# A change to a kernel

A Trainium2 kernel in Tile. Each change is traced through the code before it is run; then its result is given, and at the end why.

## The inputs

From the reference program:

~~~python
D_MODEL = 1024
BATCH = 1
SEQ = 256
DEPTH = 2
GRID_W = 64
CTX_LEN = 256
EPS = 1e-6
ROPE_THETA = 10000.0
ROT_DIM = 32
Q_BLOCK = 128
DA_HEADS = 6
DA_DIM = ROT_DIM
DA_VDIM = 2 * DA_DIM
DA_W = DA_HEADS * DA_VDIM
MLA_HEADS = 6
MLA_Q_RANK = 256
MLA_KV_RANK = 128
MLA_NOPE = 64
MLA_ROPE = ROT_DIM
MLA_VDIM = 64
MLA_W = MLA_HEADS * MLA_VDIM
HG_HEADS = 4
HG_KDIM = 128
HG_VDIM = 64
HG_CHUNK = 64
HG_KW = HG_HEADS * HG_KDIM
HG_VW = HG_HEADS * HG_VDIM
FORGET_FLOOR = 1e-30
D_MIX = DA_W + MLA_W + HG_VW
D_IN = 3 * DA_W + MLA_Q_RANK + MLA_KV_RANK + MLA_ROPE + 3 * HG_KW + 2 * HG_VW
D_FF = 4 * D_MODEL
N_MOD = 6
kernel_name = 'hybrid_parallel_group_dit_block'
_drawn_inputs = setup_inputs
def setup_inputs(seed: int = 0) -> dict:
    key = jax.random.key(seed)
    ks = jax.random.split(key, 24)
    f32 = jnp.float32
    def nrm(k, shape, scale):
        return jax.random.normal(k, shape, f32) * scale
    return {
        'x': nrm(ks[0], (BATCH, SEQ, D_MODEL), 1.0),
        'c': nrm(ks[1], (BATCH, D_MODEL), 1.0),
        'ctx': nrm(ks[2], (BATCH, CTX_LEN, D_MODEL), 1.0),
        'c_ctx': nrm(ks[3], (D_MODEL,), 1.0),
        'w_mod': nrm(ks[4], (DEPTH, D_MODEL, N_MOD * D_MODEL), 0.5 * D_MODEL ** -0.5),
        'b_mod': nrm(ks[5], (DEPTH, N_MOD * D_MODEL), 0.01),
        'g_mix': 1.0 + nrm(ks[6], (DEPTH, D_MODEL), 0.05),
        'g_mlp': 1.0 + nrm(ks[7], (DEPTH, D_MODEL), 0.05),
        'w_in': nrm(ks[8], (DEPTH, D_MODEL, D_IN), D_MODEL ** -0.5),
        'w_out': nrm(ks[9], (DEPTH, D_MIX, D_MODEL), D_MIX ** -0.5),
        'da_lambda': nrm(ks[10], (DEPTH, 4, DA_DIM), 0.1),
        'da_subln_g': 1.0 + nrm(ks[11], (DEPTH, DA_VDIM), 0.05),
        'mla_g_cq': 1.0 + nrm(ks[12], (DEPTH, MLA_Q_RANK), 0.05),
        'mla_g_ckv': 1.0 + nrm(ks[13], (DEPTH, MLA_KV_RANK), 0.05),
        'mla_w_uq': nrm(ks[14], (DEPTH, MLA_Q_RANK, MLA_HEADS * (MLA_NOPE + MLA_ROPE)), MLA_Q_RANK ** -0.5),
        'mla_w_ukv': nrm(ks[15], (DEPTH, MLA_KV_RANK, MLA_HEADS * (MLA_NOPE + MLA_VDIM)), MLA_KV_RANK ** -0.5),
        'hg_lower_bounds': 1.0 + nrm(ks[16], (2, DEPTH, HG_KW), 0.1),
        'hg_norm_g': 1.0 + nrm(ks[17], (DEPTH, HG_VDIM), 0.05),
        'w_ff1': nrm(ks[18], (DEPTH, D_MODEL, D_FF), D_MODEL ** -0.5),
        'w_ff2': nrm(ks[19], (DEPTH, D_FF, D_MODEL), D_FF ** -0.5),
        'g_final': 1.0 + nrm(ks[20], (D_MODEL,), 0.05),
    }
def setup_inputs(seed=0):
    import zlib
    import numpy as np
    out = dict(_drawn_inputs(seed))
    spreads = {}
    factors = {'g_mix': 3.174,
     'da_lambda': 5.566,
     'da_subln_g': 5.664,
     'mla_g_cq': 8.0,
     'mla_g_ckv': 8.0,
     'hg_lower_bounds': 8.0,
     'hg_norm_g': 8.0}
    for name, (base, spread) in spreads.items():
        noise = np.random.default_rng([zlib.crc32(name.encode()), seed]).standard_normal(out[name].shape)
        drawn = base * np.exp(spread * noise) if base else spread * noise
        out[name] = jnp.asarray(drawn.astype(out[name].dtype))
    for name, factor in factors.items():
        out[name] = (out[name] * factor).astype(out[name].dtype)
    return out
~~~

## The kernel

This version passes the check below. Parts that the changes do not touch are left out, as marked.

~~~python
import math
from contextlib import ExitStack
import numpy as np
import concourse.bass as bass
from concourse import mybir
from concourse._compat import with_exitstack
F32 = mybir.dt.float32
F32R = mybir.dt.float32r
I32 = mybir.dt.int32
U8 = mybir.dt.uint8
AF = mybir.ActivationFunctionType
ALU = mybir.AluOpType
AX = mybir.AxisListType
DM = 1024
NTOK = 512
KT = 8
DEPTH = 2
EPS = 1e-6
MAGIC = float(0x5F3759DF)
C_DAQ, C_DAK, C_DAV, C_CQ, C_CKV, C_KR, C_HQ, C_HZF, C_HZB, C_HV = (
    0, 384, 768, 1152, 1408, 1536, 1568, 2080, 2592, 3104)
def mix(t, m, base, nblk, two):
    p = t.ap[0]
    return bass.AP(t.tensor, t.offset + base, [[p[0], p[1]], [2 * m, nblk], [two, 2], [1, m]])
def mixT(t, m, base, nblk, two):
    p = t.ap[0]
    return bass.AP(t.tensor, t.offset + base, [[p[0], p[1]], [2 * m, nblk], [two, 2], [0, m]])
@with_exitstack
def net(ctx: ExitStack, tc, x, c, cx, c_ctx, w_mod, b_mod, g_mix, g_mlp, w_in, w_out, da_lambda, da_subln_g,
# ... lines 30 to 32 left out
    V, S, G, PE = nc.vector, nc.scalar, nc.gpsimd, nc.tensor
    const = ctx.enter_context(tc.tile_pool(name="const", bufs=1))
# ... lines 35 to 37 left out
    def psum(tag, shape=(128, 512)):
        return pp.tile(list(shape), F32, tag=tag, name=tag, bufs={"mm": 4, "sc": 2, "tp": 2}[tag])
    ident = const.tile([128, 128], F32, name="ident")
# ... lines 41 to 45 left out
    masks = const.tile([128, 5, 128], U8, name="masks")
# ... lines 47 to 59 left out
    ghg = const.tile([128, DEPTH, 64], F32, name="ghg")
    S.dma_start(out=csb[:, 0, :], in_=c[0].rearrange("(p k) -> p k", k=KT))
    S.dma_start(out=csb[:, 1, :], in_=c_ctx.rearrange("(p k) -> p k", k=KT))
    S.dma_start(out=ident, in_=k_ident)
    V.memset(scm, 0.0)
    V.memset(vec2, 0.0)
    S.dma_start(out=vec1[0:96, :], in_=b_mod.rearrange("l (i p) -> (l i) p", p=128))
    S.dma_start(out=vec1[96:112, :], in_=g_mix.rearrange("l (i p) -> (l i) p", p=128))
    S.dma_start(out=vec1[112:128, :], in_=g_mlp.rearrange("l (i p) -> (l i) p", p=128))
    S.dma_start(out=vec2[0:8, :], in_=g_final.rearrange("(i p) -> i p", p=128))
    S.dma_start(out=vec2[8:24, :], in_=hg_lb.rearrange("a l (i p) -> (a l i) p", p=128))
    S.dma_start(out=vec2[24:28, :], in_=g_cq.rearrange("l (i p) -> (l i) p", p=128))
    S.dma_start(out=vec2[28:30, :], in_=g_ckv)
# ... lines 73 to 76 left out
    S.activation(out=csg, in_=csb, func=AF.Sigmoid)
    V.tensor_mul(out=scm[:, :, 0:2].rearrange("p k r -> p r k"), in0=csg, in1=csb)
# ... lines 79 to 82 left out
    def wunit(W, r0, nk, c0, ncol, extra=None):
# ... lines 84 to 92 left out
        S.copy(out=wh, in_=raw)
        V.tensor_sub(out=wl, in0=raw, in1=wh.bitcast(F32))
        return wh, wl
    def mm3(ps, lh, ll, rh, rl, start, stop):
        PE.matmul(ps, lh, rh, start=start, stop=False)
        PE.matmul(ps, lh, rl, start=False, stop=False)
        PE.matmul(ps, ll, rh, start=False, stop=stop)
    def lin_fm(W, r0, c0, ncol, nk, rhs, T, evac):
        per = min(nk, 1024 // ncol)
        nt = ncol // 128
        pss = [psum("mm") for _ in range(nt)]
        for k0 in range(0, nk, per):
            wh, wl = wunit(W, r0 + k0 * 128, per, c0, ncol)
            for i in range(nt):
                for k in range(per):
                    a, b = rhs(k0 + k)
                    cs = slice(128 * i, 128 * i + 128)
                    mm3(pss[i][:, 0:T], wh[:, k, cs], wl[:, k, cs], a, b, k0 + k == 0, k0 + k == nk - 1)
                if k0 + per == nk:
                    evac(i, pss[i][:, 0:T])
            yield
    def lin_tm(W, c0, ncol, extra, lhs, tiles, evac, nsel):
        n = ncol + (extra[1] if extra else 0)
        pss = {t: psum("mm") for t in tiles}
        for k0 in range(0, KT, 2):
            wh, wl = wunit(W, k0 * 128, 2, c0, ncol, extra)
            for t in tiles:
                w = nsel(t) if nsel else n
                for k in range(2):
                    a, b = lhs(k0 + k, t)
                    ps = pss[t][:, 0:w]
                    st, sp = k0 + k == 0, k0 + k == KT - 1
                    PE.matmul(ps, a, wh[:, k, 0:w], start=st, stop=False)
                    PE.matmul(ps, a, wl[:, k, 0:w], start=False, stop=False)
                    PE.matmul(ps, b, wh[:, k, 0:w], start=False, stop=sp)
                if k0 == KT - 2:
                    evac(t, pss[t])
            yield
    def rstd_small(ss, n, dim, tagp="rs"):
        mh = ap_.tile([128, 8], F32, tag="rs_m", name="rs_m", bufs=2)[:, 0:n]
        nh = ap_.tile([128, 8], F32, tag="rs_n", name="rs_n", bufs=2)[:, 0:n]
        y = ap_.tile([128, 8], F32, tag=tagp, name=tagp, bufs=4)[:, 0:n]
        t = ap_.tile([128, 8], F32, tag="rs_t", name="rs_t", bufs=2)[:, 0:n]
        V.tensor_scalar(out=mh, in0=ss, scalar1=1.0 / dim, scalar2=EPS, op0=ALU.mult, op1=ALU.add)
        V.tensor_scalar(out=y.bitcast(I32), in0=mh.bitcast(I32), scalar1=1, scalar2=None, op0=ALU.logical_shift_right)
        V.tensor_scalar(out=y.bitcast(I32), in0=y.bitcast(I32), scalar1=-1.0, scalar2=MAGIC, op0=ALU.mult, op1=ALU.add)
        V.tensor_scalar(out=nh, in0=mh, scalar1=-0.5, scalar2=None, op0=ALU.mult)
        for _ in range(3):
            V.tensor_mul(out=t, in0=y, in1=y)
            V.tensor_mul(out=t, in0=t, in1=nh)
            V.scalar_tensor_tensor(out=y, in0=t, scalar=1.5, in1=y, op0=ALU.add, op1=ALU.mult)
        return y
# ... lines 145 to 150 left out
        ps = psum("tp")
# ... lines 152 to 155 left out
    def sq_update(k, T0):
        T = NTOK - T0
# ... lines 158 to 165 left out
    def big_tile(nm):
        return wp.tile([128, KT, NTOK], F32R, tag="h", name=nm, bufs=2)
    def norm_mod(l, which, T0):
        T = NTOK - T0
        nt = T // 128
        ss = stats(acc_state["a"], nt)
# ... lines 172 to 177 left out
        for k in range(KT):
            t = ap_.tile([128, 512], F32, tag="ntmp", name="nt", bufs=2)
            V.tensor_mul(out=t[:, 0:T], in0=bc[:, 0:T], in1=xT[:, k, T0:])
            for r, a, b in streams:
                S.activation(out=t[:, a - T0:b - T0], in_=t[:, a - T0:b - T0], func=AF.Identity,
                             scale=Gm[l][:, which, r, k:k + 1], bias=modT[l][:, r, sh0 + k:sh0 + k + 1])
# ... lines 184 to 188 left out
    def mod_group(l, g):
        started.append(1)
        ps = psum("mm")
        for k in range(KT):
            for hf in range(2):
                raw = raw_tile()
                c0 = g * 2048 + hf * 1024
# ... lines 196 to 202 left out
        V.tensor_copy(out=sb, in_=ps)
        tp = psum("tp")
# ... lines 205 to 219 left out
    def drain(g):
        for _ in g:
            pass
    g0 = mod_group(0, 0)
    for t in range(4):
# ... lines 225 to 227 left out
        for hf in range(2):
            tp = psum("sc")
# ... lines 230 to 238 left out
    tp = psum("tp")
    PE.transpose(tp[:, 0:128], vec1, ident)
    V.tensor_copy(out=vT1, in_=tp[:, 0:128])
    tp = psum("tp")
    PE.transpose(tp[:, 0:32], vec2, ident[0:32, 0:32])
    V.tensor_copy(out=vT2, in_=tp[:, 0:32])
    drain(g0)
    for tl, src in ((rot, k_rot), (cosT, k_cos), (sinT, k_sin), (krc, k_krc), (krs, k_krs)):
        S.dma_start(out=tl, in_=src)
    maskf = raw_tile()[:, 0:640].rearrange("p (m t) -> p m t", m=5)
    S.dma_start(out=maskf, in_=k_mask)
# ... lines 250 to 253 left out
    lv = lamv.rearrange("p l (a b) d -> p l a b d", b=2)
    V.tensor_mul(out=lp, in0=lv[:, :, :, 0, :], in1=lv[:, :, :, 1, :])
    V.tensor_reduce(out=ls, in_=lp, axis=AX.X, op=ALU.add)
    S.activation(out=ls, in_=ls, func=AF.Exp)
    V.tensor_sub(out=neglam, in0=ls[:, :, 1], in1=ls[:, :, 0])
    lam_init = [0.8 - 0.6 * math.exp(-0.3 * l) for l in range(DEPTH)]
    for l in range(DEPTH):
        V.tensor_scalar(out=neglam[:, l:l + 1], in0=neglam[:, l:l + 1], scalar1=-lam_init[l], scalar2=None, op0=ALU.add)
        V.tensor_scalar(out=gsub[:, l, :], in0=gsub[:, l, :], scalar1=1.0 - lam_init[l], scalar2=None, op0=ALU.mult)
    lbt = const.tile([128, 2, 2, 4], F32, name="lbt")
    lbm = const.tile([128, 2, 4], F32, name="lbm")
    lb1 = const.tile([128, 2, 4], F32, name="lb1")
    oml = const.tile([128, 2, 4], F32, name="oml")
    lbv = vT2[:, 8:24].rearrange("p (a l h) -> p a l h", a=2, l=2)
    V.tensor_max(out=lbm, in0=lbv[:, :, 0, :], in1=lbv[:, :, 1, :])
    for l in range(2):
        V.tensor_sub(out=lbt[:, :, l, :], in0=lbv[:, :, l, :], in1=lbm)
    S.activation(out=lbt, in_=lbt, func=AF.Exp)
    V.tensor_add(out=lbm, in0=lbt[:, :, 0, :], in1=lbt[:, :, 1, :])
    V.reciprocal(out=lbm, in_=lbm)
    for l in range(2):
        V.tensor_mul(out=lbt[:, :, l, :], in0=lbt[:, :, l, :], in1=lbm)
    V.tensor_add(out=lb1, in0=lbt[:, :, 0, :], in1=lbt[:, :, 1, :])
    V.tensor_sub(out=lb1, in0=lb1, in1=lbt[:, :, 0, :])
    V.tensor_scalar(out=oml, in0=lb1, scalar1=-1.0, scalar2=1.0, op0=ALU.mult, op1=ALU.add)
    sctx.close()
    def fill(n=1):
        while n > 0 and fillers:
            try:
                next(fillers[0])
                n -= 1
            except StopIteration:
                fillers.pop(0)
    def fill_end():
        if fillers and started:
            while started and fillers:
                fill(1)
    def fill_all():
        while fillers:
            fill(1)
    def layer(l):
        last = l == DEPTH - 1
        T0q = 256 if last else 0
        Tq = NTOK - T0q
# ... lines 298 to 312 stand in the diff
                return True
# ... lines 314 to 323 stand in the diff
            S.copy(out=dav[:, t, :], in_=ps[:, 0:384])
            if t < 2:
                V.tensor_copy(out=krt[:, t, :], in_=ps[:, 384:416])
            else:
                i = t - 2
                ks = dap.tile([128, 32], F32, tag="ks", name="ks", bufs=2)
# ... lines 330 to 332 left out
                t2 = dap.tile([128, 2, 2, 8], F32, tag="kt2", name="kt2", bufs=2)
# ... lines 334 to 337 left out
        def rope_evac(dst, ps, n):
            if n > 256:
                S.copy(out=dst[:, 0:n - 256], in_=ps[:, 0:n - 256])
            xr = dap.tile([128, 256], F32, tag="rx", name="rx", bufs=1)
            S.copy(out=xr, in_=ps[:, n - 256:n])
            rp = psum("tp")
            PE.matmul(rp[:, 0:256], rot, xr, start=True, stop=True)
            V.tensor_mul(out=dst[:, n - 256:n], in0=rp[:, 0:256], in1=sinT)
# ... lines 346 to 352 stand in the diff
                PE.transpose(tp[:, 128 * j:128 * j + 128], P[:, 128 * j:128 * j + 128], ident)
            PT = pool.tile([128, 512], F32, tag="PT", name="PT", bufs=2)
# ... lines 355 to 372 stand in the diff
                        j = 32 * (2 * h + cc)
                        ps = psum("mm")
                        PE.matmul(ps[:, 0:W], qT[j:j + 32, q0:q0 + 128], kT[j:j + 32, 0:W], start=True, stop=True)
                        V.tensor_reduce(out=mx[:, cc:cc + 1], in_=ps[:, 0:W], axis=AX.X, op=ALU.max)
# ... lines 377 to 383 stand in the diff
                    V.reciprocal(out=rc, in_=sm)
                    V.scalar_tensor_tensor(out=cf, in0=sm[:, 0:1], scalar=rc[:, 1:2], in1=neglam[:, l:l + 1],
# ... lines 386 to 392 stand in the diff
                        PE.matmul(op[:, 0:64], PT[:, 128 * j:128 * j + 128], dav[:, j, 64 * hd:64 * hd + 64],
# ... lines 394 to 601 stand in the diff
                k = k0 + i
                for r, a, b in streams:
                    V.scalar_tensor_tensor(out=xT[:, k, a:b], in0=ps[:, a - T0q:b - T0q],
                                           scalar=modT[l][:, r, gofs + k:gofs + k + 1], in1=xT[:, k, a:b],
                                           op0=ALU.mult, op1=ALU.add)
                if sq:
# ... lines 608 to 629 stand in the diff
            return a, b
        uqh, uql = split(None, [128, 2, 576], "uq")
        for i in range(2):
            raw = raw_tile()[:, 0:576]
            nc.sync.dma_start(out=raw, in_=w_uq[l, 128 * i:128 * i + 128, :])
            S.copy(out=uqh[:, i, :], in_=raw)
            V.tensor_sub(out=uql[:, i, :], in0=raw, in1=uqh[:, i, :].bitcast(F32))
        ukh, ukl = split(None, [128, 768], "uk")
        raw = raw_tile()[:, 0:768]
# ... lines 639 to 644 stand in the diff
        ss = stats(sq, 4)
        r = rstd_small(ss, 4, 128)
        bc = psum("sc")
        rows_to_bcast(bc, r, range(4))
        V.scalar_tensor_tensor(out=ckv, in0=bc, scalar=vT2[:, 28 + l:29 + l], in1=ckv, op0=ALU.mult, op1=ALU.mult)
        ckh, ckl = split(None, [128, 512], "ck")
        S.copy(out=ckh, in_=ckv)
        V.tensor_sub(out=ckl, in0=ckv, in1=ckh.bitcast(F32))
        S.activation(out=sq2[:, 0:Tq], in_=cq[:, 0, 0:Tq], func=AF.Square)
        sq3 = mp.tile([128, 512], F32, tag="msq", name="msq", bufs=2)
        S.activation(out=sq3[:, 0:Tq], in_=cq[:, 1, 0:Tq], func=AF.Square)
        V.tensor_add(out=sq3[:, 0:Tq], in0=sq3[:, 0:Tq], in1=sq2[:, 0:Tq])
        ss = stats(sq3, nq)
        r = rstd_small(ss, nq, 256)
        rq = mp.tile([128, 4], F32, name="rq")
        V.tensor_scalar(out=rq[:, 0:nq], in0=r, scalar1=96 ** -0.5, scalar2=None, op0=ALU.mult)
        cqh, cql = split(None, [128, 2, 512], "cq")
        for i in range(2):
            gcol = vT2[:, 24 + 2 * l + i:25 + 2 * l + i]
# ... lines 664 to 669 stand in the diff
        for t in range(4):
            ps = psum("mm")
            ts = slice(128 * t, 128 * t + 128)
            pv = ps[:, 0:384].rearrange("p (h e) -> p h e", h=6)
            PE.matmul(pv, ckh[:, ts], uvh, start=True, stop=False)
            PE.matmul(pv, ckh[:, ts], uvl, start=False, stop=False)
            PE.matmul(pv, ckl[:, ts], uvh, start=False, stop=True)
            S.copy(out=mv[:, t, :], in_=ps[:, 0:384])
        kp = psum("sc")
# ... lines 679 to 684 left out
        def mla_head(hd):
# ... lines 686 to 690 left out
            cs = slice(96 * hd, 96 * hd + 96)
# ... lines 692 to 703 left out
        def mla_pair(p):
            o = mp.tile([128, nq, 2, 64], F32, tag="om", name="om", bufs=2)
            for h in range(2):
                hd = 2 * p + h
                kb, qb = mla_head(hd)
                yield
                for qi, qt in enumerate(qtiles):
                    nk = 2 if qt < 2 else 4
                    W = 128 * nk
                    q0 = 128 * qt - T0q
                    mx = mp.tile([128, 3], F32, tag="mmx", name="mmx", bufs=4)
                    ps = psum("sc")
                    PE.matmul(ps[:, 0:W], qb[:, q0:q0 + 128], kb[:, 0:W], start=True, stop=True)
# ... lines 717 to 723 stand in the diff
                    V.reciprocal(out=rr, in_=mx[:, 2:3])
                    tp = psum("tp")
                    for j in range(nk):
                        PE.transpose(tp[:, 128 * j:128 * j + 128], pt[:, 128 * j:128 * j + 128], ident)
                    PT = mp.tile([128, 512], F32, tag="mPT", name="mPT", bufs=2)
                    V.tensor_copy(out=PT[:, 0:W], in_=tp[:, 0:W])
                    op = psum("tp")
                    for j in range(nk):
                        PE.matmul(op[:, 0:64], PT[:, 128 * j:128 * j + 128], mv[:, j, 64 * hd:64 * hd + 64],
                                  start=(j == 0), stop=(j == nk - 1))
                    S.activation(out=o[:, qi, h, :], in_=op[:, 0:64], func=AF.Copy, scale=rr)
# ... lines 735 to 753 stand in the diff
            for grp in range(2):
                hid = {}
                def ev_ff(j0):
                    def ev(i, ps):
                        a = fp.tile([128, 512], F32R, tag="fa", name="fa", bufs=16)
                        b = fp.tile([128, 512], F32R, tag="fb", name="fb", bufs=16)
                        t = ap_.tile([128, 512], F32, tag="ntmp", name="fr", bufs=2)
                        S.activation(out=t[:, 0:Tq], in_=ps, func=AF.Relu)
                        V.tensor_mul(out=t[:, 0:Tq], in0=t[:, 0:Tq], in1=t[:, 0:Tq])
                        S.copy(out=a[:, 0:Tq], in_=t[:, 0:Tq])
                        V.tensor_sub(out=b[:, 0:Tq], in0=t[:, 0:Tq], in1=a[:, 0:Tq].bitcast(F32))
                        hid[j0 + i] = (a, b)
                    return ev
                for cc in range(8):
                    drain(lin_fm(w_ff1[l], 0, 2048 * grp + 256 * cc, 256, KT, rhs_h, Tq, ev_ff(2 * cc)))
                rhs_f = lambda k: (hid[k][0][:, 0:Tq], hid[k][1][:, 0:Tq])
                for cc in range(4):
                    drain(lin_fm(w_ff2[l], 2048 * grp, 256 * cc, 256, 16, rhs_f, Tq, ev_res(40, 2 * cc, grp == 1)))
# ... lines 772 to 776 left out
    ss = stats(acc_state["a"], 2)
    r = rstd_small(ss, 2, DM)
    for k in range(KT):
        S.activation(out=xT[:, k, 256:], in_=xT[:, k, 256:], func=AF.Copy, scale=vT2[:, k:k + 1])
    for t in range(2):
        ob = raw_tile()
        for hf in range(2):
            tp = psum("sc")
# ... lines 785 to 789 left out
def constants():
# ... lines 791 to 808 left out
    masks = [((s // (2 * m) == t // (2 * m)) & (s // m != t // m)) for m in (1, 2, 4, 8)]
# ... lines 810 to 822 left out
def kernel(**inputs):
# ... lines 824 to 831 left out
    for name in _INS + list(consts):
        a = _np.ascontiguousarray(inputs[name] if name in inputs else consts[name])
        arrays[f"in_{name}_dram"] = a
        args.append(nc.dram_tensor(f"in_{name}_dram", a.shape, _mybir.dt.from_np(a.dtype), kind="ExternalInput").ap())
    for i, (shape, dtype) in enumerate(_OUTS):
        dt = _mybir.dt.from_np(_np.dtype(dtype))
        args.append(nc.dram_tensor(f"out_{i}_dram", shape, dt, kind="ExternalOutput").ap())
# ... lines 839 to 843 left out
~~~

## The check

Each version is built for the chip and then run in the instruction-level simulator with its race detector on. The run must end, and the outputs must be finite and agree with the reference within bounds. A version can fail by a data race, a semaphore race, a deadlock, NaN or inf, wrong values, a read of memory that it has not written, or a refusal by the build. The simulator fills memory that was never written with NaN and refuses most reads of bytes that still belong to an earlier tile. Tile gives a tile its slot at its first write; tiles of one tag take their slots in the order in which the code first writes them, while other ready work may be reordered; a deadlock over slots is found when the kernel is built. The race detector takes semaphore waits and drains, with what follows from them, as order. Queue order serves between TensorE's matmuls and transposes, except in the row-tile case below; on another engine it does not order a compute instruction's write after an earlier compute instruction's read, whatever the distance. It also counts as data races, when nothing orders them, two engines on one PSUM bank and 32-partition quadrant, reads included; two matmuls from different row tiles of one tiling mode into one bank and quadrant; and two Pool instructions in which different Q7 cores both read or both write the same 16 partitions, the cores being counted from each operand's start partition. A wait on an engine's compute instruction covers its earlier compute instructions. Most reads of SBUF or PSUM bytes last written under another tensor's name are refused, padding included.

## Change 1, to the kernel above

~~~diff
--- before.py
+++ after.py
@@ -298,15 +298,14 @@
         qtiles = [2, 3] if last else [0, 1, 2, 3]
         nq = len(qtiles)
         Wi = w_in[l]
-        lctx, hctx, dctx, tctx = ExitStack(), ExitStack(), ExitStack(), ExitStack()
+        lctx, hctx = ExitStack(), ExitStack()
         lp_ = lctx.enter_context(tc.tile_pool(name=f"ly{l}", bufs=1))
+        dap = lctx.enter_context(tc.tile_pool(name=f"da{l}", bufs=1))
         hp = hctx.enter_context(tc.tile_pool(name=f"hg{l}", bufs=1))
-        dap = dctx.enter_context(tc.tile_pool(name=f"da{l}", bufs=1))
         hh, hl = norm_mod(l, 0, 0)
         rhs_all = lambda k: (hh[:, k, :], hl[:, k, :])
         rhs_q = lambda k: (hh[:, k, T0q:], hl[:, k, T0q:])
         lhs_t = lambda k, t: (hh[:, k, 128 * t:128 * t + 128], hl[:, k, 128 * t:128 * t + 128])
-        bgq = []
         def step(g):
             try:
                 next(g)
@@ -314,10 +313,165 @@
             except StopIteration:
                 return False
         hg_live = [True]
-        def bg(n):
+        def pump(gs, n):
             for _ in range(n):
-                while bgq and not step(bgq[0]):
-                    bgq.pop(0)
+                while gs and not step(gs[0]):
+                    gs.pop(0)
+        Fg = [hp.tile([128, 2, 2, 2, 2, 128], F32, name=f"Fg{g}") for g in range(2)]
+        KE = [hp.tile([128, 2, 2, 2, 2, 128], F32, name=f"KE{g}") for g in range(2)]
+        hq = [hp.tile([128, 2, 2, 2, 128], F32, name=f"hq{g}") for g in range(2)]
+        hv = hp.tile([128, 4, 256], F32, name="hv")
+        gt = hp.tile([128, 4, 256], F32, name="gt")
+        obuf = lp_.tile([128, 4, 256], F32, name="obuf")
+        prs = [1] if last else [0, 1]
+        def ev_z(d, g):
+            def ev(i, ps):
+                h = 2 * g + i
+                pv = ps.rearrange("p (r c t) -> p r c t", r=2, c=2)
+                fo = Fg[g][:, :, d, :, i, :]
+                ko = KE[g][:, :, d, :, i, :]
+                S.activation(out=fo, in_=pv, func=AF.Sigmoid)
+                S.activation(out=ko, in_=pv, func=AF.Sigmoid, scale=-1.0)
+                if l:
+                    V.tensor_scalar(out=fo, in0=fo, scalar1=oml[:, d, h:h + 1], scalar2=lb1[:, d, h:h + 1],
+                                    op0=ALU.mult, op1=ALU.add)
+                    V.tensor_scalar(out=ko, in0=ko, scalar1=oml[:, d, h:h + 1], scalar2=None, op0=ALU.mult)
+                V.tensor_scalar(out=fo, in0=fo, scalar1=1e-30, scalar2=None, op0=ALU.max)
+            return ev
+        def ev_hq(g):
+            def ev(i, ps):
+                S.copy(out=hq[g][:, prs[0]:, :, i, :], in_=ps.rearrange("p (r c t) -> p r c t", c=2, t=128))
+            return ev
+        def ev_hv(t, ps):
+            S.copy(out=hv[:, t, :], in_=ps[:, 0:256])
+            if t in qtiles:
+                S.activation(out=gt[:, t, :], in_=ps[:, 256:512], func=AF.Sigmoid)
+                V.tensor_mul(out=gt[:, t, :], in0=gt[:, t, :], in1=ps[:, 256:512])
+        hgs = {}
+        D = 512
+        def hg_intra(g, pr):
+            withq = pr in prs
+            fc = Fg[g][:, pr].rearrange("p d c h t -> p d (c h) t")
+            kc = KE[g][:, pr].rearrange("p d c h t -> p d (c h) t")
+            hgs[g, pr] = st = {}
+            if withq:
+                qc = hq[g][:, pr].rearrange("p c h t -> p (c h) t")
+                st["QP"] = QP = hp.tile([128, 2, 4, 128], F32, tag="QP", name="QP", bufs=2)
+                st["AT"] = AT = hp.tile([128, 4, 128], F32, tag="AT", name="AT", bufs=2)
+                kd = hp.tile([128, 4, 128], F32, tag="Kt", name="kd", bufs=2)
+                V.tensor_add(out=kd, in0=kc[:, 0], in1=kc[:, 1])
+                V.tensor_mul(out=QP, in0=fc, in1=qc.unsqueeze(1).to_broadcast([128, 2, 4, 128]))
+                ps = psum("sc", (128, 4, 128))
+                for h in range(4):
+                    PE.matmul(ps[:, h, :], kd[:, h, :], qc[:, h, :], start=True, stop=True)
+                S.copy(out=AT, in_=ps)
+                psb = None
+                yield
+            for lv, m in enumerate((1, 2, 4, 8, 16, 32, 64)):
+                nb = 64 // m
+                if withq:
+                    if m <= 16:
+                        Kt = hp.tile([128, 4, 128], F32, tag="Kt", name="Kt", bufs=2)
+                        S.copy(out=Kt.rearrange("p h (b t m) -> p (h b) t m", t=2, m=m), in_=mix(kc, m, 0, 4 * nb, m + D))
+                    if m <= 8:
+                        ps = psum("sc", (128, 4, 128))
+                        for h in range(4):
+                            PE.matmul(ps[:, h, :], Kt[:, h, :], mix(QP[:], m, 128 * h + D, nb, m - D), start=True, stop=True)
+                        V.copy_predicated(out=AT, mask=masks[:, lv, :].unsqueeze(1).to_broadcast([128, 4, 128]), data=ps)
+                    else:
+                        if m == 16:
+                            psb = psum("sc", (128, 4, 128))
+                        for h in range(4):
+                            if m == 16:
+                                for j in range(0, 128, 32):
+                                    PE.matmul(psb[j:j + 32, h, j:j + 32], Kt[:, h, j:j + 32],
+                                              mix(QP[:], m, 128 * h + D + j, 1, m - D), start=True, stop=True,
+                                              tile_position=(0, j))
+                            else:
+                                for j in range(0, 128, 2 * m):
+                                    PE.matmul(psb[j:j + m, h, j + m:j + 2 * m], kc[:, 0, h, j:j + m],
+                                              QP[:, 0, h, j + m:j + 2 * m], start=True, stop=True, tile_position=(0, j))
+                                    PE.matmul(psb[j + m:j + 2 * m, h, j:j + m], kc[:, 1, h, j + m:j + 2 * m],
+                                              QP[:, 1, h, j:j + m], start=True, stop=True, tile_position=(0, j + m))
+                km = mix(kc, m, 0, 4 * nb, m + D)
+                V.tensor_mul(out=km, in0=km, in1=mixT(fc, m, m, 4 * nb, D - m))
+                if withq:
+                    qm = mix(QP[:], m, D, 4 * nb, m - D)
+                    V.tensor_mul(out=qm, in0=qm, in1=mixT(fc, m, D + m, 4 * nb, -D - m))
+                fa = fc.rearrange("p d h (b t m) -> p (d h b) t m", t=2, m=m)
+                V.tensor_mul(out=fa[:, :, 0, 0], in0=fa[:, :, 0, 0], in1=fa[:, :, 1, 0])
+                if m < 16 or not withq:
+                    yield
+            if withq:
+                V.copy_predicated(out=AT, mask=masks[:, 4, :].unsqueeze(1).to_broadcast([128, 4, 128]), data=psb)
+                yield
+        def hg_inter(g, pr, Sin):
+            Sf, Sb = Sin
+            up = psum("sc", (128, 2, 4, 64))
+            for d in range(2):
+                cs = [d] if pr == 1 else [0, 1]
+                tp = psum("tp", (128, 4, 128))
+                for c in cs:
+                    for h in range(2):
+                        PE.transpose(tp[:, 2 * c + h, :], KE[g][:, pr, d, c, h, :], ident)
+                kt = hp.tile([128, 4, 128], F32, tag="Kt", name="ktok", bufs=2)
+                sl = slice(2 * cs[0], 2 * cs[-1] + 2)
+                S.copy(out=kt[:, sl, :], in_=tp[:, sl, :])
+                for c in cs:
+                    for h in range(2):
+                        hd = 2 * g + h
+                        PE.matmul(up[:, d, 2 * c + h, :], kt[:, 2 * c + h, :], hv[:, 2 * pr + c, 64 * hd:64 * hd + 64],
+                                  start=True, stop=True)
+            def push(d, c, Sp):
+                Sn = hp.tile([128, 2, 64], F32, tag=f"S{d}", name=f"S{d}", bufs=4)
+                u = up[:, d, 2 * c:2 * c + 2, :]
+                if Sp is None:
+                    V.tensor_copy(out=Sn, in_=u)
+                else:
+                    V.tensor_mul(out=Sn, in0=Sp, in1=Fg[g][:, pr, d, c, :, 0:1].to_broadcast([128, 2, 64]))
+                    V.tensor_add(out=Sn, in0=u, in1=Sn)
+                return Sn
+            Sfm, Sbm = push(0, 0, Sf), push(1, 1, Sb)
+            Sout = (push(0, 1, Sfm), push(1, 0, Sbm)) if pr == 0 else None
+            yield
+            if pr in prs:
+                QP, AT = hgs[g, pr]["QP"], hgs[g, pr]["AT"]
+                op = psum("sc", (128, 2, 2, 64))
+                for c in range(2):
+                    for h in range(2):
+                        hd = 2 * g + h
+                        terms = [(AT[:, 2 * c + h, :], hv[:, 2 * pr + c, 64 * hd:64 * hd + 64])]
+                        a, b = (Sf, Sbm) if c == 0 else (Sfm, Sb)
+                        if a is not None:
+                            terms.append((QP[:, 0, 2 * c + h, :], a[:, h, :]))
+                        if b is not None:
+                            terms.append((QP[:, 1, 2 * c + h, :], b[:, h, :]))
+                        for i, (x1, x2) in enumerate(terms):
+                            PE.matmul(op[:, c, h, :], x1, x2, start=(i == 0), stop=(i == len(terms) - 1))
+                S.copy(out=obuf[:, 2 * pr:2 * pr + 2, 128 * g:128 * g + 128], in_=op.rearrange("p c h e -> p c (h e)"))
+                yield
+            return Sout
+        def hg_gate(pr):
+            o = obuf[:, 2 * pr:2 * pr + 2, :].rearrange("p c (h e) -> p (c h) e", h=4)
+            sq = hp.tile([128, 8, 64], F32, tag="Kt", name="osq", bufs=2)
+            ss = hp.tile([128, 8], F32, tag="oss", name="oss", bufs=2)
+            S.activation(out=sq, in_=o, func=AF.Square)
+            V.tensor_reduce(out=ss, in_=sq, axis=AX.X, op=ALU.add)
+            r = rstd_small(ss, 8, 64)
+            V.tensor_mul(out=o, in0=o, in1=r.unsqueeze(2).to_broadcast([128, 8, 64]))
+            V.tensor_mul(out=o, in0=o, in1=gt[:, 2 * pr:2 * pr + 2, :].rearrange("p c (h e) -> p (c h) e", h=4))
+            V.tensor_mul(out=o, in0=o, in1=ghg[:, l, :].unsqueeze(1).to_broadcast([128, 8, 64]))
+        def hg_gen():
+            for g in range(2):
+                yield from hg_intra(g, 0)
+                S0 = yield from hg_inter(g, 0, (None, None))
+                if g and not last:
+                    hg_gate(0)
+                    yield
+                yield from hg_intra(g, 1)
+                yield from hg_inter(g, 1, S0)
+            hg_gate(1)
+            yield
         dav = dap.tile([128, 4, 384], F32, name="dav")
         krt = lp_.tile([128, 4, 32], F32, name="krt")
         def ev_dav(t, ps):
@@ -346,7 +500,7 @@
             V.tensor_mul(out=xr, in0=xr, in1=cosT)
             V.tensor_add(out=dst[:, n - 256:n], in0=dst[:, n - 256:n], in1=xr)
         dsc = 32 ** -0.5
-        oda = {}
+        DT = []
         def transpose_p(P, nk, pool):
             tp = psum("tp")
             for j in range(nk):
@@ -355,18 +509,17 @@
             S.copy(out=PT[:, 0:128 * nk], in_=tp[:, 0:128 * nk])
             return PT
         def da_pair(p, qT, kT):
-            o = hp.tile([128, nq, 2, 64], F32, tag="oda", name="oda", bufs=3)
-            oda[p] = o
+            o = DT[0].tile([128, nq, 2, 64], F32, tag="oda", name="oda", bufs=2)
             for qi, qt in enumerate(qtiles):
                 nk = 2 if qt < 2 else 4
                 W = 128 * nk
                 q0 = 128 * qt - T0q
                 for h in range(2):
-                    mx = dap.tile([128, 2], F32, tag="mx", name="mx", bufs=3)
-                    nb = dap.tile([128, 2], F32, tag="nb", name="nb", bufs=3)
-                    sm = dap.tile([128, 2], F32, tag="sm", name="sm", bufs=3)
-                    rc = dap.tile([128, 2], F32, tag="rc", name="rc", bufs=3)
-                    cf = dap.tile([128, 1], F32, tag="cf", name="cf", bufs=3)
+                    mx = DT[0].tile([128, 2], F32, tag="mx", name="mx", bufs=3)
+                    nb = DT[0].tile([128, 2], F32, tag="nb", name="nb", bufs=3)
+                    sm = DT[0].tile([128, 2], F32, tag="sm", name="sm", bufs=3)
+                    rc = DT[0].tile([128, 2], F32, tag="rc", name="rc", bufs=3)
+                    cf = DT[0].tile([128, 1], F32, tag="cf", name="cf", bufs=3)
                     P = []
                     pss = []
                     for cc in range(2):
@@ -377,7 +530,7 @@
                         pss.append(ps)
                     V.tensor_scalar(out=nb, in0=mx, scalar1=-dsc, scalar2=None, op0=ALU.mult)
                     for cc in range(2):
-                        pt = dap.tile([128, 512], F32, tag="P", name="P", bufs=3)
+                        pt = DT[0].tile([128, 512], F32, tag="P", name="P", bufs=3)
                         S.activation(out=pt[:, 0:W], in_=pss[cc][:, 0:W], func=AF.Exp, scale=dsc,
                                      bias=nb[:, cc:cc + 1], accum_out=sm[:, cc:cc + 1])
                         P.append(pt)
@@ -386,7 +539,7 @@
                                            op0=ALU.mult, op1=ALU.mult)
                     V.scalar_tensor_tensor(out=P[0][:, 0:W], in0=P[1][:, 0:W], scalar=cf, in1=P[0][:, 0:W],
                                            op0=ALU.mult, op1=ALU.add)
-                    PT = transpose_p(P[0], nk, dap)
+                    PT = transpose_p(P[0], nk, DT[0])
                     op = psum("tp")
                     hd = 2 * p + h
                     for j in range(nk):
@@ -394,208 +547,24 @@
                                   start=(j == 0), stop=(j == nk - 1))
                     S.activation(out=o[:, qi, h, :], in_=op[:, 0:64], func=AF.Copy, scale=rc[:, 0:1])
                     yield
-            sq = dap.tile([128, 512], F32, tag="P", name="osq", bufs=3)
+            sq = DT[0].tile([128, 512], F32, tag="P", name="osq", bufs=3)
             ov = o.rearrange("p q h e -> p (q h) e")
             n = 2 * nq
             S.activation(out=sq[:, 0:64 * n], in_=o.rearrange("p q h e -> p (q h e)"), func=AF.Square)
-            ss = dap.tile([128, 8], F32, tag="dss", name="dss", bufs=2)
+            ss = DT[0].tile([128, 8], F32, tag="dss", name="dss", bufs=2)
             V.tensor_reduce(out=ss[:, 0:n], in_=sq[:, 0:64 * n].rearrange("p (n e) -> p n e", e=64), axis=AX.X, op=ALU.add)
             r = rstd_small(ss[:, 0:n], n, 64)
             V.tensor_mul(out=ov, in0=ov, in1=r.unsqueeze(2).to_broadcast([128, n, 64]))
             V.tensor_mul(out=ov, in0=ov, in1=gsub[:, l, :].unsqueeze(1).to_broadcast([128, n, 64]))
+            emit_y(p, lambda i, qt: o[:, i].rearrange("p h e -> p (h e)"))
             yield
-        drain(lin_tm(Wi, C_DAV, 384, (C_KR, 32), lhs_t, [0, 1, 2, 3], ev_dav, None))
-        RD = 1 if last else 2
-        for p in range(3):
-            qT = dap.tile([128, 512], F32, tag="daq", name="daq", bufs=3)
-            kT = dap.tile([128, 512], F32, tag="dak", name="dak", bufs=3)
-            for _ in lin_fm(Wi, 0, C_DAQ + 128 * p, 128, KT, rhs_q, Tq, lambda i, ps: rope_evac(qT, ps, Tq)):
-                bg(RD)
-            for _ in lin_fm(Wi, 0, C_DAK + 128 * p, 128, KT, rhs_all, 512, lambda i, ps: rope_evac(kT, ps, 512)):
-                bg(RD)
-            bgq.append(da_pair(p, qT, kT))
-        Fg = hp.tile([128, 4, 2, 4, 128], F32, name="Fg")
-        KE = hp.tile([128, 4, 2, 4, 128], F32, name="KE")
-        hq = hp.tile([128, 4, 4, 128], F32, name="hq")
-        hv = hp.tile([128, 4, 256], F32, name="hv")
-        gt = hp.tile([128, 4, 256], F32, name="gt")
-        def ev_z(d, hb):
-            def ev(i, ps):
-                h = hb + i
-                fo = Fg[:, :, d, h, :]
-                ko = KE[:, :, d, h, :]
-                pv = ps.rearrange("p (c t) -> p c t", c=4)
-                S.activation(out=fo, in_=pv, func=AF.Sigmoid)
-                S.activation(out=ko, in_=pv, func=AF.Sigmoid, scale=-1.0)
-                if l:
-                    V.tensor_scalar(out=fo, in0=fo, scalar1=oml[:, d, h:h + 1], scalar2=lb1[:, d, h:h + 1],
-                                    op0=ALU.mult, op1=ALU.add)
-                    V.tensor_scalar(out=ko, in0=ko, scalar1=oml[:, d, h:h + 1], scalar2=None, op0=ALU.mult)
-                V.tensor_scalar(out=fo, in0=fo, scalar1=1e-30, scalar2=None, op0=ALU.max)
-            return ev
-        for d, c0 in ((0, C_HZF), (1, C_HZB)):
-            for hb in (0, 2):
-                for _ in lin_fm(Wi, 0, c0 + 128 * hb, 256, KT, rhs_all, 512, ev_z(d, hb)):
-                    bg(RD)
-                    fill()
-        def ev_hq(hb):
-            def ev(i, ps):
-                S.copy(out=hq[:, T0q // 128:, hb + i, :], in_=ps.rearrange("p (c t) -> p c t", c=nq))
-            return ev
-        for hb in (0, 2):
-            for _ in lin_fm(Wi, 0, C_HQ + 128 * hb, 256, KT, rhs_q, Tq, ev_hq(hb)):
-                bg(RD)
-                fill()
-        while bgq:
-            bg(1)
-        fill_end()
-        dctx.close()
-        def ev_hv(t, ps):
-            V.tensor_copy(out=hv[:, t, :], in_=ps[:, 0:256])
-            if t in qtiles:
-                S.activation(out=gt[:, t, :], in_=ps[:, 256:512], func=AF.Sigmoid)
-                V.tensor_mul(out=gt[:, t, :], in0=gt[:, t, :], in1=ps[:, 256:512])
-        cq = lp_.tile([128, 2, 512], F32, name="cq")
-        ckv = lp_.tile([128, 512], F32, name="ckv")
-        def ev_cq(i, ps):
-            S.copy(out=cq[:, i, 0:Tq], in_=ps)
-        def ev_ckv(i, ps):
-            S.copy(out=ckv, in_=ps)
-        ht = tctx.enter_context(tc.tile_pool(name=f"ht{l}", bufs=1))
-        QPs, ATs = {}, {}
-        def hg_stage1(ch):
-            withq = ch in qtiles
-            fc = Fg[:, ch]
-            kc = KE[:, ch]
-            D = 512
-            if withq:
-                QP = ht.tile([128, 2, 4, 128], F32, tag="QP", name="QP", bufs=2)
-                AT = ht.tile([128, 4, 128], F32, tag="AT", name="AT", bufs=2)
-                QPs[ch], ATs[ch] = QP, AT
-                kd = ht.tile([128, 4, 128], F32, tag="Kt", name="kd", bufs=2)
-                V.tensor_add(out=kd, in0=kc[:, 0], in1=kc[:, 1])
-                V.tensor_mul(out=QP, in0=fc, in1=hq[:, ch].unsqueeze(1).to_broadcast([128, 2, 4, 128]))
-                ps = psum("sc", (128, 4, 128))
-                for h in range(4):
-                    PE.matmul(ps[:, h, :], kd[:, h, :], hq[:, ch, h, :], start=True, stop=True)
-                S.copy(out=AT, in_=ps)
-                psb = None
-            yield
-            for lv, m in enumerate((1, 2, 4, 8, 16, 32, 64)):
-                nb = 64 // m
-                if withq:
-                    if m <= 16:
-                        Kt = ht.tile([128, 4, 128], F32, tag="Kt", name="Kt", bufs=2)
-                        S.copy(out=Kt.rearrange("p h (b t m) -> p (h b) t m", t=2, m=m), in_=mix(kc, m, 0, 4 * nb, m + D))
-                    if m <= 8:
-                        ps = psum("sc", (128, 4, 128))
-                        for h in range(4):
-                            PE.matmul(ps[:, h, :], Kt[:, h, :], mix(QP[:], m, 128 * h + D, nb, m - D), start=True, stop=True)
-                        V.copy_predicated(out=AT, mask=masks[:, lv, :].unsqueeze(1).to_broadcast([128, 4, 128]), data=ps)
-                    else:
-                        if m == 16:
-                            psb = psum("sc", (128, 4, 128))
-                        for h in range(4):
-                            if m == 16:
-                                for j in range(0, 128, 32):
-                                    PE.matmul(psb[j:j + 32, h, j:j + 32], Kt[:, h, j:j + 32],
-                                              mix(QP[:], m, 128 * h + D + j, 1, m - D), start=True, stop=True,
-                                              tile_position=(0, j))
-                            else:
-                                for j in range(0, 128, 2 * m):
-                                    PE.matmul(psb[j:j + m, h, j + m:j + 2 * m], kc[:, 0, h, j:j + m],
-                                              QP[:, 0, h, j + m:j + 2 * m], start=True, stop=True, tile_position=(0, j))
-                                    PE.matmul(psb[j + m:j + 2 * m, h, j:j + m], kc[:, 1, h, j + m:j + 2 * m],
-                                              QP[:, 1, h, j:j + m], start=True, stop=True, tile_position=(0, j + m))
-                km = mix(kc, m, 0, 4 * nb, m + D)
-                V.tensor_mul(out=km, in0=km, in1=mixT(fc, m, m, 4 * nb, D - m))
-                if withq:
-                    qm = mix(QP[:], m, D, 4 * nb, m - D)
-                    V.tensor_mul(out=qm, in0=qm, in1=mixT(fc, m, D + m, 4 * nb, -D - m))
-                fa = fc.rearrange("p d h (b t m) -> p (d h b) t m", t=2, m=m)
-                V.tensor_mul(out=fa[:, :, 0, 0], in0=fa[:, :, 0, 0], in1=fa[:, :, 1, 0])
-                if m < 16:
-                    yield
-            if withq:
-                V.copy_predicated(out=AT, mask=masks[:, 4, :].unsqueeze(1).to_broadcast([128, 4, 128]), data=psb)
-        def hg_state(ch, d, Sprev):
-            tp = psum("tp", (128, 4, 128))
-            for h in range(4):
-                PE.transpose(tp[:, h, :], KE[:, ch, d, h, :], ident)
-            kt = ht.tile([128, 4, 128], F32, tag="Kt", name="ktok", bufs=2)
-            S.copy(out=kt, in_=tp)
-            up = psum("sc", (128, 4, 64))
-            for h in range(4):
-                PE.matmul(up[:, h, :], kt[:, h, :], hv[:, ch, 64 * h:64 * h + 64], start=True, stop=True)
-            Sn = ht.tile([128, 4, 64], F32, tag=f"S{d}", name=f"S{d}", bufs=2)
-            if Sprev is None:
-                V.tensor_copy(out=Sn, in_=up)
-            else:
-                V.tensor_mul(out=Sn, in0=Sprev, in1=Fg[:, ch, d, :, 0:1].to_broadcast([128, 4, 64]))
-                V.tensor_add(out=Sn, in0=up, in1=Sn)
-            return Sn
-        def hg_out(ch, Sf, Sb):
-            QP, AT = QPs.pop(ch), ATs.pop(ch)
-            op = psum("sc", (128, 4, 64))
-            for h in range(4):
-                terms = [(AT[:, h, :], hv[:, ch, 64 * h:64 * h + 64])]
-                if Sf is not None:
-                    terms.append((QP[:, 0, h, :], Sf[:, h, :]))
-                if Sb is not None:
-                    terms.append((QP[:, 1, h, :], Sb[:, h, :]))
-                for i, (a, b) in enumerate(terms):
-                    PE.matmul(op[:, h, :], a, b, start=(i == 0), stop=(i == len(terms) - 1))
-            o = ht.tile([128, 4, 64], F32, tag="o", name="o", bufs=2)
-            sq = ht.tile([128, 4, 64], F32, tag="Kt", name="osq", bufs=2)
-            ss = ht.tile([128, 4], F32, tag="oss", name="oss", bufs=2)
-            S.copy(out=o, in_=op)
-            S.activation(out=sq, in_=op, func=AF.Square)
-            V.tensor_reduce(out=ss, in_=sq, axis=AX.X, op=ALU.add)
-            r = rstd_small(ss, 4, 64)
-            V.tensor_mul(out=o, in0=o, in1=r.unsqueeze(2).to_broadcast([128, 4, 64]))
-            V.tensor_mul(out=o, in0=o, in1=gt[:, ch, :].rearrange("p (h e) -> p h e", h=4))
-            V.tensor_mul(out=gt[:, ch, :].rearrange("p (h e) -> p h e", h=4), in0=o,
-                         in1=ghg[:, l, :].unsqueeze(1).to_broadcast([128, 4, 64]))
-        def hg_gen():
-            yield from hg_stage1(0)
-            yield from hg_stage1(1)
-            Sf1 = hg_state(0, 0, None)
-            Sb1 = hg_state(1, 1, None)
-            yield
-            if not last:
-                hg_out(0, None, Sb1)
-                yield
-                hg_out(1, Sf1, None)
-                yield
-            Sf2 = hg_state(1, 0, Sf1)
-            Sb0 = hg_state(0, 1, Sb1)
-            yield
-            yield from hg_stage1(2)
-            yield from hg_stage1(3)
-            Sb3 = hg_state(3, 1, Sb0)
-            yield
-            hg_out(2, Sf2, Sb3)
-            yield
-            Sf3 = hg_state(2, 0, Sf2)
-            yield
-            hg_out(3, Sf3, Sb0)
-            yield
-        bgq.append(hg_gen())
-        RH = 1 if last else 2
-        for _ in lin_tm(Wi, C_HV, 512, None, lhs_t, [0, 1, 2, 3], ev_hv, lambda t: 512 if t in qtiles else 256):
-            bg(RH)
-        for i in range(2):
-            for _ in lin_fm(Wi, 0, C_CQ + 128 * i, 128, KT, rhs_q, Tq, lambda _, ps, i=i: ev_cq(i, ps)):
-                bg(RH)
-        for _ in lin_fm(Wi, 0, C_CKV, 128, KT, rhs_all, 512, ev_ckv):
-            bg(RH)
-        yh, yl = big_tile("yh"), big_tile("yl")
+        ydst = {}
         def emit_y(k, src):
             tp = psum("tp")
             for i, qt in enumerate(qtiles):
                 PE.transpose(tp[:, 128 * i:128 * i + 128], src(i, qt), ident)
-            S.copy(out=yh[:, k, T0q:], in_=tp[:, 0:Tq])
-            V.tensor_sub(out=yl[:, k, T0q:], in0=tp[:, 0:Tq], in1=yh[:, k, T0q:].bitcast(F32))
+            S.copy(out=ydst['h'][:, k, T0q:], in_=tp[:, 0:Tq])
+            V.tensor_sub(out=ydst['l'][:, k, T0q:], in0=tp[:, 0:Tq], in1=ydst['h'][:, k, T0q:].bitcast(F32))
         streams = [(0, 256, 512)] if last else [(1, 0, 256), (0, 256, 512)]
         def ev_res(gofs, k0, sq):
             def ev(i, ps):
@@ -608,22 +577,52 @@
                     sq_update(k, T0q)
             return ev
         def proj_out(k0, nk, ncol, sq):
-            rhs_y = lambda k: (yh[:, k0 + k, T0q:], yl[:, k0 + k, T0q:])
+            rhs_y = lambda k: (ydst['h'][:, k0 + k, T0q:], ydst['l'][:, k0 + k, T0q:])
             for cc in range(DM // ncol):
                 yield from lin_fm(w_out[l], 128 * k0, ncol * cc, ncol, nk, rhs_y, Tq, ev_res(16, ncol // 128 * cc, sq))
+        hgq, daq = [], []
+        RH = 2 if last else 3
+        for g in range(2):
+            for d, c0 in ((0, C_HZF), (1, C_HZB)):
+                for _ in lin_fm(Wi, 0, c0 + 256 * g, 256, KT, rhs_all, 512, ev_z(d, g)):
+                    pump(hgq, RH)
+            for _ in lin_fm(Wi, 0, C_HQ + 256 * g, 256, KT, rhs_q, Tq, ev_hq(g)):
+                pump(hgq, RH)
+            if g == 0:
+                hgq.append(hg_gen())
+                for _ in lin_tm(Wi, C_HV, 512, None, lhs_t, [0, 1, 2, 3], ev_hv, lambda t: 512 if t in qtiles else 256):
+                    pump(hgq, RH)
+        for _ in lin_tm(Wi, C_DAV, 384, (C_KR, 32), lhs_t, [0, 1, 2, 3], ev_dav, None):
+            pump(hgq, RH)
         for p in range(3):
-            emit_y(p, lambda i, qt: oda[p][:, i].rearrange("p h e -> p (h e)"))
-        for _ in proj_out(0, 3, 256, False):
-            bg(RH + 1)
-        while bgq:
-            bg(2)
+            qT = dap.tile([128, 512], F32, tag="daq", name="daq", bufs=3)
+            kT = dap.tile([128, 512], F32, tag="dak", name="dak", bufs=3)
+            for _ in lin_fm(Wi, 0, C_DAQ + 128 * p, 128, KT, rhs_q, Tq, lambda i, ps: rope_evac(qT, ps, Tq)):
+                pump(hgq, RH)
+            for _ in lin_fm(Wi, 0, C_DAK + 128 * p, 128, KT, rhs_all, 512, lambda i, ps: rope_evac(kT, ps, 512)):
+                pump(hgq, RH)
+            daq.append(da_pair(p, qT, kT))
+        cq = lp_.tile([128, 2, 512], F32, name="cq")
+        ckv = lp_.tile([128, 512], F32, name="ckv")
+        def ev_cq(i, ps):
+            S.copy(out=cq[:, i, 0:Tq], in_=ps)
+        def ev_ckv(i, ps):
+            S.copy(out=ckv, in_=ps)
+        for i in range(2):
+            for _ in lin_fm(Wi, 0, C_CQ + 128 * i, 128, KT, rhs_q, Tq, lambda _, ps, i=i: ev_cq(i, ps)):
+                pump(hgq, RH)
+        for _ in lin_fm(Wi, 0, C_CKV, 128, KT, rhs_all, 512, ev_ckv):
+            pump(hgq, RH)
+        while hgq:
+            pump(hgq, 2)
             fill()
+        hctx.close()
+        ydst['h'], ydst['l'] = big_tile("yh"), big_tile("yl")
         for k in range(2):
-            emit_y(6 + k, lambda i, qt: gt[:, qt, 128 * k:128 * k + 128])
-        tctx.close()
-        hctx.close()
+            emit_y(6 + k, lambda i, qt: obuf[:, qt, 128 * k:128 * k + 128])
         mctx = ExitStack()
         mp = mctx.enter_context(tc.tile_pool(name=f"mla{l}", bufs=1))
+        DT.append(mctx.enter_context(tc.tile_pool(name=f"dt{l}", bufs=1)))
         def split(src, shape, nm):
             a = mp.tile(shape, F32R, name=nm + "h")
             b = mp.tile(shape, F32R, name=nm + "l")
@@ -639,6 +638,7 @@
         nc.sync.dma_start(out=raw, in_=w_ukv[l])
         S.copy(out=ukh, in_=raw)
         V.tensor_sub(out=ukl, in0=raw, in1=ukh.bitcast(F32))
+        pump(daq, 2)
         sq = mp.tile([128, 512], F32, tag="msq", name="msq", bufs=2)
         sq2 = mp.tile([128, 512], F32, tag="msq", name="msq", bufs=2)
         S.activation(out=sq, in_=ckv, func=AF.Square)
@@ -664,6 +664,7 @@
             V.tensor_scalar(out=cq[:, i, 0:Tq], in0=cq[:, i, 0:Tq], scalar1=gcol, scalar2=None, op0=ALU.mult)
             S.copy(out=cqh[:, i, 0:Tq], in_=cq[:, i, 0:Tq])
             V.tensor_sub(out=cql[:, i, 0:Tq], in0=cq[:, i, 0:Tq], in1=cqh[:, i, 0:Tq].bitcast(F32))
+        pump(daq, 2)
         mv = mp.tile([128, 4, 384], F32, name="mv")
         uvh = ukh.rearrange("p (h e) -> p h e", h=6)[:, :, 64:128]
         uvl = ukl.rearrange("p (h e) -> p h e", h=6)[:, :, 64:128]
@@ -717,7 +718,7 @@
                     V.tensor_reduce(out=mx[:, 0:1], in_=ps[:, 0:W], axis=AX.X, op=ALU.max)
                     V.tensor_scalar(out=mx[:, 1:2], in0=mx[:, 0:1], scalar1=rq[:, qi:qi + 1], scalar2=-1.0,
                                     op0=ALU.mult, op1=ALU.mult)
-                    pt = mp.tile([128, 512], F32, tag="mP", name="mP", bufs=3)
+                    pt = mp.tile([128, 512], F32, tag="mP", name="mP", bufs=2)
                     S.activation(out=pt[:, 0:W], in_=ps[:, 0:W], func=AF.Exp, scale=rq[:, qi:qi + 1],
                                  bias=mx[:, 1:2], accum_out=mx[:, 2:3])
                     rr = mp.tile([128, 1], F32, tag="mrr", name="mrr", bufs=4)
@@ -735,19 +736,23 @@
                     yield
             emit_y(3 + p, lambda i, qt: o[:, i].rearrange("p h e -> p (h e)"))
             yield
-        po = proj_out(6, 2, 512, False)
+        po = [proj_out(6, 2, 256, False)]
         n = 0
+        done = 0
         for p in range(3):
             for _ in mla_pair(p):
                 n += 1
-                if n % (4 if last else 9) == 0:
-                    step(po)
+                pump(daq, 1)
+                if n % 6 == 0:
+                    pump(po, 1)
                 fill()
-        drain(po)
+        while daq:
+            pump(daq, 1)
+        pump(po, 99)
         fill_end()
         mctx.close()
         lctx.close()
-        drain(proj_out(3, 3, 256, True))
+        drain(proj_out(0, 6, 128, True))
         with tc.tile_pool(name=f"mlp{l}", bufs=1) as fp:
             hh2, hl2 = norm_mod(l, 1, T0q)
             rhs_h = lambda k: (hh2[:, k, T0q:], hl2[:, k, T0q:])
~~~

### Trace

1. The hunks in order.
- Pools: `dap` moves into `lctx`, opened before `hp`; `ht`, `dctx`, `tctx` go.
- `pump` replaces `bg`. The HG code is regrouped per head group `g` and chunk pair `pr`: `Fg[g]`, `KE[g]`, `hq[g]`, new `obuf` in `lp_`; `QP`, `AT`, `Kt`, `S0`, `S1` (now bufs 4), `oss` go to `hp`; PSUM tags `sc`, `tp`.
- `oda` dict becomes the list `DT`; the temporaries of `da_pair` move to `DT[0]`, `oda` bufs 3 to 2, `emit_y` moves inside `da_pair`.
- `emit_y` and `proj_out` take `ydst`.
- Main order: HG projections first, then DA and MLA projections, pumping `hgq`; `dt{l}` opens after `mla{l}`.
- `pump(daq, ...)` in the MLA section; `mP` bufs 3 to 2; final `proj_out(0, 6, 128, True)`.

2. When is `hv` first read against its write? `hgq.append(hg_gen())` precedes the `lin_tm` on `C_HV`. That loop runs `k0` = 0, 2, 4, 6, yields after each trip, and calls `evac` only when `k0 == KT - 2`, so `hv` is written in trip 4, before the fourth pump.
- Layer 0, `RH = 3`: nine steps precede trip 4. `hg_intra(0, 0)` has `withq` true: one yield at the start, yields at m = 1, 2, 4, 8, one after the last `copy_predicated`: six steps. Step 7, in the third pump, enters `hg_inter(0, 0, ...)`, which issues `PE.matmul(up[...], kt[...], hv[:, 2 * pr + c, 64 * hd:64 * hd + 64])` with chunks 0 and 1. Step 8 reads `hv` again in `terms`.
- No line has written `hv` by then: `ev_hv` is its only writer and comes one trip later. The removed code spent two `hg_stage1` calls of five yields each before its first `hv` read, more than the six steps (`RH = 2`) pumped before trip 4.
- Layer 1, `RH = 2`: six steps precede trip 4, and `hg_intra(0, 0)` without queries yields seven times, so that layer is ordered correctly.
The read in layer 0 precedes the first write in code order, and Tile gives `hv` its slot only at that write. This holds on every schedule. Whether the builder rejects a read of a tile without a slot, or lets it through to the simulator, the Trainium skill does not say.

3. Other pumped reads. `Fg[0]`, `KE[0]`, `hq[0]` are complete before the append. Group 1 starts after 6 + 2 + 6 + 2 = 16 steps in layer 0. Pumps give 12 steps in the `hv` loop, then 3 per yield; each `lin_fm` with ncol 256 has `per = 4`, two yields, evacuation in the second. Forward gates: steps 13 to 15 after the first yield, evacuation, steps 16 to 18. Step 17 enters `hg_intra(1, 0)`: it reads `kc[:, 1]`, `fc` for both directions and `hq[1]`, while the backward projection and `ev_hq(1)` have not been traced. A second read before write, later than step 2. In layer 1: 7 + 1 + 6 + 2 = 16 steps again; 8 in the `hv` loop, 4 per projection, so step 16 follows the backward evacuation; step 17 starts a query-free `hg_intra(1, 0)`, and `hq[1]` is written before step 19. Clean there.

4. SBUF per partition while `hp` is open, in KiB. `hp`: `Fg` 16, `KE` 16, `hq` 8, `hv` 4, `gt` 4, `QP` 8, `AT` 4, `Kt` 4, `S0` and `S1` 4, total 68. `dap`: `dav` 6, `daq` 6, `dak` 6, `rx` 1, total 19 plus small tags. `lp_`: `cq` 4, `ckv` 2, `krt` 0.5, `obuf` 4. Sum about 97.5. Old first phase: `hp` 48 + `oda` 6, `dap` 19 + `P` 6 + `PT` 4, `lp_` 6.5, about 89.5. Old second phase: 54 + `ht` about 20 + 6.5, about 80.5. The HG phase grows 8 KiB over the old peak of those phases.

5. SBUF in the MLA phase. `mp` from printed lines: `uq` 9, `uk` 6, `msq` 4, `ck` 4, `cq` 8, `mv` 6, `om` 4, `mP` 4, `mPT` 4, about 49, plus the tiles of `mla_head`. Added beside it: `dap` 19, `dt` (`oda` 4, `P` 6, `PT` 4) 14, `lp_` 10.5: 92.5 plus the unprinted tiles. Growth over the old MLA phase is 19 + 14 + 4 − 2 = 35 KiB. The persistent pools are left out, so no total can be formed; a refusal for space is possible, not shown.

6. PSUM slots. `lin_tm` holds all four `mm` slots through its trips; the pumped HG code uses only `sc` and `tp`. `psb` is created at m = 16 and consumed by `copy_predicated` with no yield between, since `m < 16 or not withq` is false. `up`, `op` and `tp` are each consumed before their yield; `up` is 2·4·64 = 512 fp32, one bank. In the MLA phase `da_pair` takes two `mm` slots while a suspended `po` holds at most two (`nt = 2`; `per = min(2, 4) = 2`, so both are evacuated before the yield). In `mla_pair` each `sc` tile is finished before its yield. Four slots suffice.

7. State slots. Tag `S0`, layer 0, per group: `Sfm`, `Sout[0]`, then `Sfm` for `pr = 1`: three tiles against `bufs=4`, with group 0 dead before group 1 needs the reuse. For `pr == 1`, `cs = [d]` fills `up[:, 0, 0:2]` and `up[:, 1, 2:4]`, exactly the slices that `push(0, 0, ...)` and `push(1, 1, ...)` read; `kt[:, sl]` covers the same indices.

8. Layout. `Fg[g][:, pr]` is [d, c, h, t] with d stride 512, matching `D = 512`; index `2 * c + h` replaces the head index. `ev_z` writes [r, c, t] from the 512 tokens. `(a, b) = (Sf, Sbm)` for c = 0 and `(Sfm, Sb)` for c = 1 match the removed `hg_out(2, Sf2, Sb3)` and `hg_out(3, Sf3, Sb0)`. `hg_gate` uses `rstd_small` with n = 8, the tile width; `obuf` chunks 2 and 3 are written for both groups before `hg_gate(1)`.

9. Output side. `ydst` and `DT` are set before the first `pump(daq, 2)`. `yh`, `yl` take the two `h` slots after the last projection reads `hh`, `hl`. Rows 0 to 2 come from `da_pair`, 3 to 5 from `mla_pair`, 6 and 7 from `obuf`. `proj_out(0, 6, 128, True)`: `per = 6`, one trip, evacuation at `k0 + per == nk`; the body of `wunit` for six tiles is left out. `qT`, `kT` are bound as arguments, three tiles in three slots.

10. Weighing. The read of `hv` before `ev_hv` in layer 0 is certain and comes first; the early read of `KE[1]`, `Fg[1]`, `hq[1]` follows it. A refusal at build, for space or for the slotless read, is possible but rests on unprinted lines. The forecast is a failure by a read of memory that has not been written.

Verdict before the run: it reads memory that it has not written, or goes out of bounds (chance of passing: 3 in 100).

### Result

The version read memory that it had not written, or went out of bounds.

~~~text
RuntimeError: Attempt to read data for sbuf tensor hv_407 (id: 90) accessed memory that's uninitialized
~~~

## Trying a fix

Step 2 found it: `hv_407` is layer 0's `hv`, read by `hg_inter` before `ev_hv` writes it. Step 3's early group 1 reads are the same slip. The repair makes `hg_gen` wait for both writers. The dropped `fill()` calls likely leave `modT` late for `po`; one `fill()` returns, with `fill_end()`.

~~~diff
--- before.py
+++ after.py
@@ -342,4 +342,6 @@
             def ev(i, ps):
                 S.copy(out=hq[g][:, prs[0]:, :, i, :], in_=ps.rearrange("p (r c t) -> p r c t", c=2, t=128))
+                if i == 1:
+                    ready.add(g)
             return ev
         def ev_hv(t, ps):
@@ -348,5 +350,8 @@
                 S.activation(out=gt[:, t, :], in_=ps[:, 256:512], func=AF.Sigmoid)
                 V.tensor_mul(out=gt[:, t, :], in0=gt[:, t, :], in1=ps[:, 256:512])
+            if t == 3:
+                ready.add("v")
         hgs = {}
+        ready = set()
         D = 512
         def hg_intra(g, pr):
@@ -464,5 +469,9 @@
         def hg_gen():
             for g in range(2):
+                while g not in ready:
+                    yield
                 yield from hg_intra(g, 0)
+                while "v" not in ready:
+                    yield
                 S0 = yield from hg_inter(g, 0, (None, None))
                 if g and not last:
@@ -617,4 +626,6 @@
             pump(hgq, 2)
             fill()
+        fill()
+        fill_end()
         hctx.close()
         ydst['h'], ydst['l'] = big_tile("yh"), big_tile("yl")
~~~

The flags are set inside the last evacuations, so no pump can trace a read of `hv`, `Fg[1]`, `KE[1]` or `hq[1]` before its write. The waits only yield and end once those loops have run. The 34 real steps of layer 0 end before the drain loop, which then fills nothing; the added `fill()` and `fill_end()` should complete the modulation group `po` needs. Unprinted filler code and later slot or race faults remain the risk. Chance of passing: 80 in 100.

The patched version passed the check.

The pass shows that with both parts of the patch in place nothing else fails this check; the patched version was not run on a chip. The waits cure the order. They also postpone work: in layer 0 three steps idle in the `hv` loop and eight in group 1. In layer 1 two steps idle before a query-free `hg_intra(1, 0)` that needed no wait. `fill()` and `fill_end()` guess at left-out lines, and no run tested that hunk alone.

## Why change 1 failed

The deciding rule comes from the code: a read that precedes the first write in program order has no write to wait for. Only `hg_inter(0, 0, ...)` reads `hv` before `ev_hv`. Before the change the ten `hg_stage1` yields protected it. A chip would be harmed too: stale SBUF bytes would enter the states and `obuf`.

The trace in hindsight. The forecast was right. Step 2 decided it, and its counts hold. Step 3's second early read also recounts correctly, and the patched version guards it with the group's entry in `ready`; that it would have failed next is not run.

One false number, in step 4: "`ht` about 20" and "about 80.5". `QP` 8, `AT` 4, `Kt` 4, `S0` and `S1` 4, `o` 2 give 22, total 82.5; the growth of 8 stands.

The result settles two doubts: the build refused neither for space (step 5) nor the early read (step 2). Steps 5, 6 and 9 rested partly on left-out lines (`mla_head`, persistent pools, `wunit`).

To carry over. When a generator is pumped from inside the loop that produces its inputs, count its yields up to the first read of each tile against the steps pumped before that tile's evacuation, separately for each layer's pump rate and branch.
